# Two-layer transformer trunk with three attention groups and squared-ReLU MLP

A Trainium2 kernel in Tile, and a series of changes to it. Each change is traced through the code, then its result is given.

The kernel keeps 256 tokens of 2048 features in `x` and runs two layers as a list of weight steps: input projections, output projections, up and down matmuls. For each step `load` fetches any new weights by DMA, `split` cuts them into a rounded high part (ScalarE) and a remainder (VectorE), and `mm` issues three TensorE products per weight block into PSUM banks. In groups 0 to 6 the first two 512-column blocks of the down projection go through `strassen_steps`, which forms seven products, some of them from weights that `prep` has summed; the other columns use `mode_b` directly. The main loop looks ahead by set numbers of steps for loads, splits (one more where `fourth` is false) and preps. Tile orders reads and writes of each tile and hands out the slots of each tag in code order.

## The inputs

The reference program's inputs, by name, type and shape:

~~~text
x: float32 [1, 256, 2048]
norm_mix: float32 [2, 2048]
w_in: float32 [2, 2048, 3840]
a_sink: float32 [2, 8]
t5_table: float32 [32, 8]
b_rpb: float32 [2, 8, 15, 31]
c_q_gain: float32 [2, 64]
c_k_gain: float32 [2, 64]
out_gain_a: float32 [2, 512]
out_gain_b: float32 [2, 512]
out_gain_c: float32 [2, 1024]
w_o: float32 [2, 2048, 2048]
norm_mlp: float32 [2, 2048]
w_up: float32 [2, 2048, 8192]
w_down: float32 [2, 8192, 2048]
norm_final: float32 [2048]
~~~

## The kernel

This version passes the check below. Parts that the changes do not touch are left out, as marked.

~~~python
from collections import deque
from contextlib import ExitStack, nullcontext
import numpy as np
import concourse.bass as bass
import concourse.tile as tile
from concourse import mybir
from concourse._compat import with_exitstack
from concourse.masks import make_identity
F32 = mybir.dt.float32
F32R = mybir.dt.float32r
AF = mybir.ActivationFunctionType
ALU = mybir.AluOpType
AX = mybir.AxisListType
P = 128
D = 2048
L = 2
NT = 2
DFF = 8192
EPS = 1e-6
NEG = -1e30
NKB = D // P
IN_CHUNKS = ("qa", "kva", "kvc", "qc0", "qc1", "vb", "b0", "b1")
OUT_ORDER = "ACB"
GROUP_BLOCKS = {"A": (0, 1), "B": (2, 3), "C": (4, 5, 6, 7)}
def f(ap):
    return ap.bitcast(F32)
@with_exitstack
def tile_trunk(ctx: ExitStack, tc: tile.TileContext, x_in, w_in, w_o, w_up, w_down,
               gains, rowp, t5, rpb, gfin, cst, onehot, out):
    nc = tc.nc
    LOOK_LOAD, LOOK_SPLIT, LOOK_PREP, BUDGET = 7, 2, 5, 2.2
    N_WARM = 6
    D_X, D_S, D_SS, D_T, D_PV, D_QK, D_RQ, D_RK, D_SQ, D_R = 6.0, 6.0, 7.0, 18.0, 6.0, 6.0, 24.0, 16.0, 6.0, 4.0
    cp = ctx.enter_context(tc.tile_pool(name="cp", bufs=1))
    wp = ctx.enter_context(tc.tile_pool(name="wp", bufs=1))
    dp = ctx.enter_context(tc.tile_pool(name="dp", bufs=1))
    sp = ctx.enter_context(tc.tile_pool(name="sp", bufs=1))
    pp = ctx.enter_context(tc.tile_pool(name="pp", bufs=1, space=bass.MemoryType.PSUM))
    drp = ctx.enter_context(tc.tile_pool(name="drp", bufs=1, space=bass.MemoryType.DRAM))
    uid = [0]
    def nm(s):
        uid[0] += 1
        return f"{s}_{uid[0]}"
    def big(dt, *shape):
        return dp.tile([P, *shape], dt, tag="big", bufs=24, name=nm("big"))
    def mid(dt, *shape):
        return dp.tile([P, *shape], dt, tag="mid", bufs=6, name=nm("mid"))
    def side(*shape):
        return sp.tile([P, 1024], F32, tag="side", bufs=4, name=nm("side"))
    def spare(dt, h):
        return wp.tile([P, 2, 512], dt, tag=f"spare{h}", bufs=1, name=nm("spare"))
    def small(n):
        return sp.tile([P, n], F32, tag="small", bufs=24, name=nm("sm"))
    def mm_bank():
        return pp.tile([P, 512], F32, tag="bank", bufs=6, name=nm("mm"))
    def tr_bank():
        return pp.tile([P, 512], F32, tag="bank", bufs=6, name=nm("tr"))
    def score_banks():
        return pp.tile([P, 4, 256], F32, tag="S", bufs=1, name=nm("S"))
    ident = cp.tile([P, P], F32, name="ident")
    make_identity(nc, ident)
    gn = cp.tile([P, L, 3, NKB], F32, name="gn")
    x = cp.tile([P, NT, D], F32, name="x")
    cs = cp.tile([P, 320], F32, name="cs")
# ... lines 65 to 67 left out
    rp = cp.tile([P, L, 136], F32, name="rp")
    full = cp.tile([P, P], F32, name="full")
    nc.vector.memset(full, 1.0)
    rrow = cp.tile([P, 256], F32, name="rrow")
    mhalf = cp.tile([P, 16], F32, name="mhalf")
    nc.vector.memset(mhalf, -0.5)
    zero1 = cp.tile([P, 1], F32, name="zero1")
    nc.vector.memset(zero1, 0.0)
    negsink = cp.tile([P, L, 8], F32, name="negsink")
    avec = drp.tile([8, 512], F32, name="avec")
    ctab, stab = {}, {}
    def load_x(c0, c1):
        nc.sync.dma_start(x[:, :, c0:c1], x_in[:, c0:c1].rearrange("(t p) d -> p t d", p=P))
    def setup_loads():
        nc.sync.dma_start(cs, cst)
        nc.sync.dma_start(rp, rowp.rearrange("p (l k) -> p l k", l=L))
    def setup_tables():
        nc.vector.tensor_scalar(negsink, rp[:, :, 0:8], -1.0, None, op0=ALU.mult)
        for l in range(L):
            nc.vector.tensor_scalar(rp[:, l, 8:72], rp[:, l, 8:72], 0.125, None, op0=ALU.mult)
            for which, off in (("q", 8), ("k", 72)):
                g = rp[:, l:l + 1, off:off + 64]
                c = cp.tile([P, NT, 64], F32, name=f"ctab_{which}{l}")
                s = cp.tile([P, NT, 64], F32, name=f"stab_{which}{l}")
# ... lines 92 to 97 left out
    def setup_avec():
        t5x = cp.tile([33, 8], F32, name="t5x")
        nc.vector.memset(t5x[32:33, :], NEG)
        nc.sync.dma_start(t5x[0:32, :], t5)
        oh = dp.tile([33, 512], F32, tag="mid", bufs=6, name="oh")
        nc.sync.dma_start(oh, onehot)
        avs = dp.tile([8, 512], F32, tag="mid", bufs=6, name="avs")
        def mm():
            avp = tr_bank()
            nc.tensor.matmul(avp[0:8, :], t5x, oh, start=True, stop=True)
            nc.vector.tensor_copy(avs, avp[0:8, :])
            nc.sync.dma_start(avec, avs)
# ... lines 110 to 115 left out
    def pinned():
        es = ExitStack()
        if hook[0]:
            for ins in (last_pe[0], last_act[0]):
                if ins is not None:
                    es.enter_context(tc.issue_after(ins))
        return es
    class Piece:
        pass
    def add(fn, cost, after=(), delay=0, front=False):
        p = Piece()
        p.fn, p.cost, p.after, p.delay, p.at, p.done = fn, cost, after, delay, cur[0], None
        bgq.insert(0 if front else len(bgq), p)
        return p
    def emit(p):
        bgq.remove(p)
        cur[0] += p.cost
        p.done = cur[0]
        p.fn()
    def tick():
        cur[0] += 2.6
        spent = 0.0
        for p in list(bgq):
            if spent and spent + p.cost > BUDGET:
                break
            if any(q.done is None for q in p.after):
                continue
            t0 = max([q.done + d for q, d in zip(p.after, p.delay)]) if p.after else p.at + p.delay
            if t0 <= cur[0]:
                emit(p)
                spent += p.cost
    def need(flag):
        while flag not in flags:
            emit(bgq[0])
    def halves(rows):
        return rows.rearrange("p k (s c) -> p s k c", s=2)
    def hprep(key, gcol, j, hT, ss, done, fin_rs, queue=True):
        def sq(t):
            junk = mid(F32, 512)
            last_sq[0] = nc.scalar.activation(junk, x[:, t, j * 512:(j + 1) * 512], AF.Square, bias=zero1[:, 0:1],
                                              accum_out=ss[:, t * 4 + j:t * 4 + j + 1]).ins
            if (j, t) == (3, 1):
                fin_rs()
# ... lines 159 to 177 left out
        def p(h):
            half(h)
            flags.add((done, 2 * j + h))
        def p1():
            p(1)
            sq(0)
            sq(1)
# ... lines 185 to 188 left out
    def mean_eps(ss, n_in, scale):
        tot = small(2)
        nc.vector.tensor_reduce(tot, ss.rearrange("p (t j) -> p t j", t=2), axis=AX.X, op=ALU.add)
        ms = small(2)
        nc.vector.tensor_scalar(ms, tot, scale, EPS, op0=ALU.mult, op1=ALU.add)
        return ms
    def rsqrt(ms, n):
        r = small(n)
        nc.gpsimd.tensor_tensor(r, ms, mhalf[:, 0:n], op=ALU.pow)
        return r
    def q_transposes(src, pr0, qT):
        ps = tr_bank()
        psv = ps.rearrange("p (k t c) -> p k t c", k=2, t=NT)
# ... lines 202 to 208 left out
        for par in range(2):
            lo, hi = 64 * par, 64 * par + 64
            nc.vector.tensor_sub(qT[64:128, par::2, :], psr[lo:hi, :, :], f(qT[0:64, par::2, :]))
    def k_transposes(src, pr0, npr, kh, kl):
        ps = tr_bank()
        psv = ps.rearrange("p (k t c) -> p k t c", k=2, t=NT)
# ... lines 215 to 224 left out
    def v_split(ps, parts, t, r):
        src = [ps[:, c0:c0 + nh * 64].rearrange("p (h d) -> p h d", h=nh) for c0, nh, _ in parts]
        for s, (_, _, V) in zip(src, parts):
            nc.scalar.activation(V[:, t, :, 0, :], s, AF.Copy, scale=r)
        for s, (_, _, V) in zip(src, parts):
            nc.vector.scalar_tensor_tensor(V[:, t, :, 1, :], s, r, f(V[:, t, :, 0, :]),
                                           op0=ALU.mult, op1=ALU.subtract)
    def rope(raw, H, which, l, outs):
# ... lines 233 to 258 left out
        r = sp.tile([P, n], F32, tag="rq", bufs=3, name=nm("rq"))
# ... lines 260 to 264 left out
    def queue_unit(u, *preps):
        after = list(preps) + last_s[-1:]
        sc = add(lambda: unit_scores(u), 0.87, after=after, delay=[D_S] * len(preps) + [D_SS])
        tr = add(lambda: unit_transp(u), 0.87, after=(sc,), delay=(D_T,))
        add(lambda: unit_pv(u), 0.87, after=(tr,), delay=(D_PV,))
        last_s.append(sc)
    def unit_scores(u):
        S = score_banks()
# ... lines 273 to 310 left out
    def unit_transp(u):
        u.ph = big(F32R, 2, 512)
        u.pl = big(F32R, 2, 512)
        for kb in range(2):
            ps = tr_bank()
            for s in range(4):
                c = u.col(s)
                nc.tensor.transpose(ps[:, c * P:(c + 1) * P], u.p[:, s, kb * P:(kb + 1) * P], ident)
            nc.scalar.copy(u.ph[:, kb, :], ps)
            nc.vector.tensor_sub(u.pl[:, kb, :], ps, f(u.ph[:, kb, :]))
    def unit_pv(u):
# ... lines 322 to 337 left out
        ot = dp.tile([64, 512], F32, tag="mid", bufs=6, name=nm("ot"))
        nc.scalar.copy(ot, ps[64:128, :])
        raw = u.raw()
        for par in range(2):
            rows = slice(64 * par, 64 * par + 64)
            if u.kind == "B":
                nc.vector.tensor_add(raw[rows, u.blk, :], ps[0:64, par * 256:(par + 1) * 256],
                                     ot[:, par * 256:(par + 1) * 256])
            else:
                pv = ps.rearrange("p (h c) -> p h c", h=4)
                ov = ot.rearrange("p (h c) -> p h c", h=4)
                nc.vector.tensor_add(raw[rows, :, u.qb * P:(u.qb + 1) * P], pv[0:64, par::2, :], ov[:, par::2, :])
        if u.last:
            add(lambda: u.finish(raw), 0.0, delay=2.6, front=True)
    def mix_prep(l, grp, blk, raw, mixT, sqacc, done):
        m = big(F32R, 2, 2, 256)
# ... lines 354 to 360 left out
        nc.gpsimd.tensor_mul(sq, raw, raw)
        first = blk == GROUP_BLOCKS[grp][0]
        if first:
            acc = sp.tile([P, 256], F32, tag="sqacc", bufs=3, name=nm("sqacc"))
            sqacc[grp] = acc
            nc.gpsimd.tensor_add(acc, sq[:, 0, :], sq[:, 1, :])
        else:
            acc = sqacc[grp]
            for kk in range(2):
                nc.gpsimd.tensor_add(acc, acc, sq[:, kk, :])
        if blk == GROUP_BLOCKS[grp][-1]:
            add(lambda: mix_rs(l, grp, acc, done), 0.45, delay=D_SQ)
            flags.add(("mix", l, grp))
    def mix_rs(l, grp, acc, done):
        ps = tr_bank()
        for t in range(NT):
            nc.tensor.matmul(ps[:, t * 64:(t + 1) * 64], acc[:, t * P:(t + 1) * P], full[:, 0:64], start=True, stop=True)
        ms = small(2)
        nc.vector.tensor_scalar(ms, ps[:, 0:128].rearrange("p (t c) -> p t c", t=2)[:, :, 0],
                                1.0 / (256 * len(GROUP_BLOCKS[grp])), EPS, op0=ALU.mult, op1=ALU.add)
        done["r" + grp] = rsqrt(ms, 2)
        flags.add(("mixr", l, grp))
    steps = []
    class Step:
        def __init__(self, src, kk, n, pre, mm, fourth=True, loads=None, prep=None, raw=None, post=None):
            self.src, self.kk, self.n, self.pre, self.mm, self.fourth = src, kk, n, pre, mm, fourth
            self.loads, self.prep, self.raw, self.post = loads or [], prep, raw, post
    def mode_b(banks, h_tile, wh, wl, sub, first, last, n=512, blocks=(0, 1), lo_last=False):
        def one(t, i, part):
            kk = sub[i]
            a = h_tile[i][:, int(part == "lh"), kk, t * P:(t + 1) * P]
            return nc.tensor.matmul(banks[t][:, 0:n], a, (wl if part == "hl" else wh)[:, i, :],
                                    start=first and i == 0 and part == "hh",
                                    stop=last and i == len(sub) - 1 and part == stop).ins
        if hook[0]:
            stop = "hl"
            for part in ("hh", "lh", "hl"):
                with pinned():
                    ins = [one(t, i, part) for t in blocks for i in range(len(sub))]
                last_pe[0] = ins[-1]
                if part == "hh":
                    hook[0]()
            return
        if lo_last:
            stop = "hl"
            for part in ("hh", "lh", "hl"):
                for t in blocks:
                    for i in range(len(sub)):
                        one(t, i, part)
            return
        stop = "lh"
        for t in blocks:
            for i in range(len(sub)):
                for part in ("hh", "hl", "lh"):
                    one(t, i, part)
    state = {}
    def layer_steps(l):
        st = {"hT": [None] * 8, "ss": small(8), "mixT": [None] * 8, "sqacc": {}, "rg": {}, "V": {}, "q": {}, "k": {}}
        state[l] = st
        def rs_mix():
            st["r"] = rsqrt(mean_eps(st["ss"], 4, 1.0 / D), 2)
        def mlp_rs():
            r = rsqrt(mean_eps(st["ss2"], 4, 1.0 / D), 2)
            def rows():
                dg = mid(F32, 2, P)
                for t in range(NT):
                    nc.vector.tensor_scalar(dg[:, t, :], ident, r[:, t:t + 1], None, op0=ALU.mult)
                ps = tr_bank()
                for t in range(NT):
                    nc.tensor.matmul(ps[:, t * P:(t + 1) * P], full, dg[:, t, :], start=True, stop=True)
                nc.vector.tensor_copy(rrow, ps[:, 0:256])
                flags.add(("rrow", l))
            add(rows, 0.45, delay=D_R, front=True)
        st["rs_mix"] = rs_mix
        def proj_evac(name, banks):
            r = st["r"]
            if name in ("b0", "b1"):
                qs = big(F32, NT, 512)
                for t in range(NT):
                    nc.scalar.activation(qs[:, t, :], banks[t], AF.Copy, scale=r[:, t:t + 1])
                qT, kh, kl = big(F32R, 4, 256), big(F32R, 4, 256), big(F32R, 4, 256)
                pq = add(lambda: q_transposes(qs, 0, qT), 0.45, delay=D_QK)
                i = int(name[1])
                pk = add(lambda: k_transposes(qs, 2, 2, kh, kl), 0.45, after=(pq,), delay=(2.6,))
                for u in range(2):
                    queue_unit(b_unit(l, st, 4 * i + 2 * u, qT, kh, kl), pq, pk)
            elif name == "vb":
                V = [big(F32R, NT, 4, 2, 64) for _ in range(2)]
                st["V"]["B"] = V
                for t in range(NT):
                    v_split(banks[t], [(0, 4, V[0]), (256, 4, V[1])], t, r[:, t:t + 1])
            elif name == "kvc":
                raw = mid(F32, NT, 4, 64)
                V = big(F32R, NT, 4, 2, 64)
# ... lines 455 to 460 left out
                def outs(t, a, b):
                    nc.gpsimd.tensor_add(ks[:, t, :].rearrange("p (h d) -> p h d", h=4), a, b)
# ... lines 463 to 472 left out
                def outs(t, a, b):
                    nc.gpsimd.tensor_add(qs[:, t, :].rearrange("p (h d) -> p h d", h=8), a, b)
# ... lines 475 to 493 left out
            else:
                ks = mid(F32, NT, P)
                V = mid(F32R, NT, 2, 2, 64)
# ... lines 497 to 506 left out
        for name in IN_CHUNKS:
# ... lines 508 to 512 left out
            for k in range(nst):
                src = w_in[l, ti]
                ti += 1
                def pre(k=k, nk=nk):
                    need((("mix", l), (k * nk + nk - 1) // 2))
                def mm(wh, wl, k=k, nk=nk, nst=nst, n=n, box=box, name=name):
                    if k == 0:
                        box["b"] = [mm_bank(), mm_bank()]
                    hts = [halves(st["hT"][(k * nk + i) // 2]) for i in range(nk)]
                    mode_b(box["b"], hts, wh, wl, [(k * nk + i) % 2 for i in range(nk)], k == 0, k == nst - 1, n)
                    if k == nst - 1:
                        proj_evac(name, box["b"])
                steps.append(Step(src, nk, n, pre, mm))
        st["hT2"], st["ss2"] = [None] * 8, small(8)
        i = 0
        for grp in OUT_ORDER:
            blks = GROUP_BLOCKS[grp]
            for j in range(4):
                box = {}
                for bi, blk in enumerate(blks):
                    src = w_o[l, i]
                    i += 1
                    def pre(grp=grp):
                        need(("mix", l, grp))
                    def mm(wh, wl, grp=grp, j=j, bi=bi, blk=blk, nb=len(blks), box=box):
                        if bi == 0:
                            box["b"] = [mm_bank(), mm_bank()]
                        mode_b(box["b"], [st["mixT"][blk]] * 2, wh, wl, [0, 1], bi == 0, bi == nb - 1)
                        if bi == nb - 1:
                            need(("mixr", l, grp))
                            r = st["rg"]["r" + grp]
                            for t in range(NT):
                                xs = x[:, t, j * 512:(j + 1) * 512]
                                nc.vector.scalar_tensor_tensor(xs, box["b"][t], r[:, t:t + 1], xs,
                                                               op0=ALU.mult, op1=ALU.add)
                            if grp == OUT_ORDER[-1]:
                                hprep(l, 2, j, st["hT2"], st["ss2"], ("mlp", l), mlp_rs)
                    steps.append(Step(src, 2, 512, pre, mm))
        uT, sT = {}, {}
        def up_steps(g):
            out_, evacs = [], []
            for q in range(4 * g, 4 * g + 4):
                box = {}
                def evac(q=q, box=box):
                    need(("rrow", l))
                    a = mid(F32, 2, 256)
                    for i in range(2):
                        nc.scalar.copy(a[:, i, :], box["b"][i][:, 256:512])
                        nc.vector.tensor_add(a[:, i, :], a[:, i, :], box["b"][i][:, 0:256])
                    nc.vector.scalar_tensor_tensor(
                        a, a, 0.0, rrow.rearrange("p (o c) -> p o c", o=1).to_broadcast([P, 2, 256]),
                        op0=ALU.max, op1=ALU.mult)
                    nc.scalar.activation(a, a, AF.Square, bias=zero1[:, 0:1])
                    u = big(F32R, 2, 2, 256)
                    nc.scalar.copy(u[:, 0], a)
                    nc.vector.tensor_sub(u[:, 1], a, f(u[:, 0]))
                    uT[q] = u
                    if q < 28:
                        sums_of(q, a)
                for s in range(4):
                    def pre(s=s):
                        need((("mlp", l), 2 * s + 1))
                    def mm(wh, wl, s=s, q=q, box=box, evac=evac):
                        if s == 0:
                            box["b"] = [mm_bank(), mm_bank()]
                        for kk in range(4):
                            ht = st["hT2"][2 * s + kk // 2][:, kk % 2, :]
                            for fs in range(2):
                                nc.tensor.matmul(box["b"][fs], wh[:, kk, fs * P:(fs + 1) * P], ht,
                                                 start=s == 0 and kk == 0, stop=False, skip_group_check=True)
                        for kk in range(4):
                            ht = st["hT2"][2 * s + kk // 2][:, kk % 2, :]
                            for fs in range(2):
                                nc.tensor.matmul(box["b"][fs][:, 0:256], wl[:, kk, fs * P:(fs + 1) * P], ht[:, 0:256],
                                                 start=False, stop=s == 3 and kk == 3, skip_group_check=True)
                        if s == 3 and q > 0:
                            evac()
                    out_.append(Step(w_up[l, q * 4 + s], 4, 256, pre, mm, fourth=False,
                                     post=evacs[0] if (q, s) == (1, 0) else None))
                    if s == 0:
                        evacs.append(evac)
            return out_
        def sums_of(q, a):
            v = a.rearrange("p k (t c) -> p (k t) c", t=2)
            sm = mid(F32, 4, P)
            a11, a21, a12 = v[:, 0, :], v[:, 1, :], v[:, 2, :]
            nc.vector.tensor_sub(sm[:, 0:2, :], v[:, 0:4:3, :], v[:, 1:2, :].to_broadcast([P, 2, P]))
            nc.vector.scalar_tensor_tensor(sm[:, 2, :], sm[:, 1, :], -1.0, a11, op0=ALU.mult, op1=ALU.subtract)
            nc.vector.scalar_tensor_tensor(sm[:, 3, :], sm[:, 2, :], -1.0, a12, op0=ALU.mult, op1=ALU.subtract)
            t = big(F32R, 2, 4, P)
            nc.scalar.copy(t[:, 0], sm)
            nc.vector.tensor_sub(t[:, 1], sm, f(t[:, 0]))
            sT[q] = t
        def down_steps(g, js):
            out_ = []
            for j in js:
                box = {}
                for k in range(4):
                    def mm(wh, wl, j=j, k=k, box=box):
                        if k == 0:
                            box["b"] = [mm_bank(), mm_bank()]
                            box["w"] = []
                        final = l == L - 1 and g == 7 and j == 3
                        hts = [uT[4 * g + k]] * 2
                        mode_b(box["b"], hts, wh, wl, [0, 1], k == 0, k == 3, blocks=(0,) if final else (0, 1),
                               lo_last=g < 7)
                        box["w"].append((hts, wh, wl))
                        if k < 3:
                            return
                        def evac(t):
                            xs = x[:, t, j * 512:(j + 1) * 512]
                            nc.vector.tensor_add(xs, xs, box["b"][t])
                        if final:
                            evac(0)
                            final_block(0)
                            tail = [mm_bank(), mm_bank()]
                            for c in range(2):
                                cols = slice(c * 256, c * 256 + 256)
                                for i, (hts, vh, vl) in enumerate(box["w"]):
                                    mode_b([None, tail[c]], hts, vh[:, :, cols], vl[:, :, cols], [0, 1],
                                           i == 0, i == 3, n=256, blocks=(1,))
                                xs = x[:, 1, 1536 + c * 256:1792 + c * 256]
                                nc.vector.tensor_add(xs, xs, tail[c][:, 0:256])
                                square_cols(1, 1536 + c * 256, 256, fin["ss"][:, 7 + c:8 + c])
                            final_block(1)
                            return
                        evac(0)
                        evac(1)
                        if g == 7:
                            layer_end(l, j)
                    out_.append(Step(w_down[l, (g * 4 + j) * 4 + k], 2, 512, None, mm, fourth=g == 7))
            return out_
        def strassen_steps(g):
            raw, t2, box = {}, {}, {}
            def src(par, j, h):
                return w_down[l, g * 16 + (par * 2 + j) * 2 + h]
            def left(name, q):
                if name[0] == "A":
                    t, kk = int(name[1]) - 1, int(name[2]) - 1
                    return [uT[q][:, i, kk, t * P:(t + 1) * P] for i in range(2)]
                return [sT[q][:, i, "3124".index(name[1]), :] for i in range(2)]
            def evac(bank, t, j, sign):
                xs = x[:, t, j * 512:(j + 1) * 512]
                op = nc.vector.tensor_add if sign > 0 else nc.vector.tensor_sub
                op(xs, xs, bank)
            plan = [("P1", "A11", "a", True, (0, 0, 1)), ("P6", "S2", "a", False, (1, 0, 1)),
                    ("P7", "S3", "d", True, (1, 1, -1)), ("P5", "S1", "a", False, (1, 1, -1)),
                    ("P3", "S4", "a", False, (0, 1, -1)), ("P2", "A12", "b", True, (0, 0, 1)),
                    ("P4", "A22", "d", False, (1, 0, 1))]
            out_ = []
            for name, lf, bk, fresh, dst in plan:
                for h in range(2):
                    def mm(wh, wl, name=name, lf=lf, bk=bk, fresh=fresh, dst=dst, h=h):
                        if (name, h) == ("P1", 0):
                            pair = score_banks().rearrange("p (b i) n -> p b (i n)", i=2)
                            box["a"], box["d"] = pair[:, 0], pair[:, 1]
                        if (name, h) == ("P2", 0):
                            box["b"] = mm_bank()
                        o = box[bk]
                        ops = [left(lf, 2 * h + i + 4 * g) for i in range(2)]
                        for a, w in ((0, wh), (1, wh), (0, wl)):
                            for i in range(2):
                                nc.tensor.matmul(o, ops[i][a], w[:, i, :], skip_group_check=True,
                                                 start=fresh and h == 0 and i == 0 and a == 0 and w is wh,
                                                 stop=h == 1 and i == 1 and w is wl)
                        if h == 1:
                            evac(o, *dst)
                    loads, prep, get = [], None, None
                    if name == "P1":
                        loads = [(("B11", h), src(0, 0, h), lambda h=h: spare(F32, h))]
                        get = lambda h=h: raw["B11", h]
                    elif name == "P6":
                        loads = [(("B12", h), src(0, 1, h), None), (("B22", h), src(1, 1, h), None)]
                        def prep(h=h):
                            nc.vector.tensor_add(raw["B11", h], raw["B11", h], raw["B12", h])
                            t2[h] = big(F32, 2, 512)
                            nc.vector.tensor_add(t2[h], raw["B22", h], raw["B11", h])
                        get = lambda h=h: t2[h]
                    elif name == "P7":
                        def prep(h=h):
                            nc.vector.tensor_add(raw["B12", h], raw["B12", h], raw["B22", h])
                        get = lambda h=h: raw["B12", h]
                    elif name == "P5":
                        get = lambda h=h: raw["B11", h]
                    elif name == "P3":
                        get = lambda h=h: raw["B22", h]
                    elif name == "P2":
                        loads = [(("B21", h), src(1, 0, h), None)]
                        get = lambda h=h: raw["B21", h]
                    else:
                        def prep(h=h):
                            nc.vector.tensor_add(t2[h], raw["B21", h], t2[h])
                        get = lambda h=h: t2[h]
                    stp = Step(None, 2, 512, None, mm, fourth=False, prep=prep, raw=get,
                               loads=[(raw, k, v, w) for k, v, w in loads])
                    out_.append(stp)
            return out_
        steps.extend(up_steps(0))
        for g in range(7):
            ss = down_steps(g, (2, 3)) + up_steps(g + 1)
            hs = strassen_steps(g)
            order = [0, 0]
            for p_ in range(7):
                order += [1, 0, 1] + ([0, 0] + [0] * (p_ in (1, 3, 5)) if p_ < 6 else [])
            assert order.count(0) == len(ss) and order.count(1) == len(hs), (order.count(0), order.count(1))
            steps.extend(hs.pop(0) if o else ss.pop(0) for o in order)
        steps.extend(down_steps(7, range(4)))
    def layer_end(l, j):
        if l + 1 < L:
            st = state[l + 1]
            hprep(l + 1, 0, j, st["hT"], st["ss"], ("mix", l + 1), st["rs_mix"])
        else:
            final_chunk(j)
    fin = {}
    def final_chunk(j):
        if not fin:
            fin["ss"] = small(9)
            fin["g"] = [big(F32, 1024) for _ in range(2)]
            for h in range(2):
                nc.sync.dma_start(fin["g"][h], gfin[:, h * 1024:(h + 1) * 1024])
        for t in range(NT):
            square(j, t)
            xs = x[:, t, j * 512:(j + 1) * 512]
            nc.gpsimd.tensor_mul(xs, xs, fin["g"][j // 2][:, (j % 2) * 512:(j % 2) * 512 + 512])
    def square(j, t):
        square_cols(t, j * 512, 512, fin["ss"][:, t * 4 + j:t * 4 + j + 1])
    def square_cols(t, c, n, acc):
        junk = mid(F32, 512)
        nc.scalar.activation(junk[:, 0:n], x[:, t, c:c + n], AF.Square, bias=zero1[:, 0:1], accum_out=acc)
# ... lines 742 to 756 left out
    def bias_a(kv):
        pair = []
        for h in range(2):
            tb = side()[:, 0:768].rearrange("p (h k) -> p h k", h=2)
            nc.sync.dma_start(tb, bass.AP(tensor=avec.tensor, offset=avec.offset + (kv * 4 + 2 * h) * 512,
                                          ap=[[1, P], [512, 2], [1, 384]]))
            pair.append(tb)
        return pair
    def g_unit(l, st, kind, kv, qb, qT, kh, kl, V, bias=None, rq=None):
        u = Unit()
        u.rq = rq
# ... lines 768 to 773 left out
        def raw():
            if key not in st:
                st[key] = mid(F32, 2, 256)
            return st[key]
        u.raw = raw
        blk = kv + GROUP_BLOCKS[kind][0]
        u.finish = lambda r: mix_prep(l, kind, blk, r, st["mixT"], st["sqacc"], st["rg"])
        return u
    def b_unit(l, st, h0, qT, kh, kl):
        u = Unit()
        u.kind, u.l, u.qT, u.kh, u.kl = "B", l, qT, kh, kl
        hq = h0 % 4
        u.slot = lambda s: (hq + s % 2, hq + s % 2, s // 2)
        u.col = lambda s: (s % 2) * 2 + s // 2
        u.vh = [hq, hq + 1]
        tc_ = big(F32, 2, 6, 64)
        for h in range(2):
            tb = side()
            for rr in range(2):
                off = ((l * 8 + h0 + h) * 15 + rr + 4) * 127
                nc.sync.dma_start(tb[64 * rr:64 * rr + 64, 0:699], bass.AP(
                    tensor=rpb.tensor, offset=rpb.offset + off, ap=[[1, 64], [1, 699]]))
            nc.gpsimd.tensor_add(tc_[:, h], tb[:, 0:762].rearrange("p (a b) -> p a b", b=127)[:, :, 0:64],
                                 mask_b.rearrange("p (o d) -> p o d", o=1).to_broadcast([P, 6, 64]))
        tf = tc_.rearrange("p h a b -> p h (a b)")
        u.bias = lambda b: tf[:, :, b * P:b * P + 256][:, :, ::-1]
        blk = h0 // 4
        key = ("raw", "B", blk)
        u.blk = (h0 // 2) % 2
        u.last = u.blk == 1
        def raw():
            if key not in st:
                st[key] = mid(F32, 2, 256)
            return st[key]
        u.raw = raw
        u.V = st["V"]["B"][h0 // 4]
        u.finish = lambda r: mix_prep(l, "B", blk + GROUP_BLOCKS["B"][0], r, st["mixT"], st["sqacc"], st["rg"])
        return u
    for l in range(L):
        layer_steps(l)
    raw_t, hi_t, lo_t = {}, {}, {}
    fourth = [0]
    def load(i, halves=False):
        s = steps[i]
        for d, key, src, make in s.loads:
            w = make() if make else side().rearrange("p (k n) -> p k n", k=2)
            nc.sync.dma_start(w, src.rearrange("p (k n) -> p k n", k=2))
            d[key] = w
        if s.src is None:
            return
        w = wp.tile([P, s.kk, s.n], F32, tag="wraw", bufs=5, name=nm("wraw"))
        src = s.src.rearrange("p (k n) -> p k n", k=s.kk)
        for part in ([slice(0, 1), slice(1, 2)] if halves else [slice(0, s.kk)]):
            nc.sync.dma_start(w[:, part], src[:, part])
        raw_t[i] = w
    def split(i):
        s = steps[i]
        w = s.raw() if s.raw else raw_t.pop(i)
        fourth[0] += s.fourth
        if s.fourth and fourth[0] % 4 == 0:
            h, lo = [spare(F32R, e).rearrange("p k n -> p (k n)").rearrange("p (k n) -> p k n", k=s.kk) for e in range(2)]
        else:
            h = wp.tile([P, s.kk, s.n], F32R, tag="whi", bufs=3, name=nm("whi"))
            lo = wp.tile([P, s.kk, s.n], F32R, tag="wlo", bufs=3, name=nm("wlo"))
        for part in ([slice(0, 1), slice(1, 2)] if i < 1 else [slice(0, s.kk)]):
            act = nc.scalar.copy(h[:, part], w[:, part]).ins
            last_lo[0] = nc.vector.tensor_sub(lo[:, part], w[:, part], f(h[:, part])).ins
        last_act[0] = act
        hi_t[i], lo_t[i] = h, lo
    st0 = state[0]
    nl = ns = npr = 0
    warm = cp.tile([P, 512], F32R, name="warm")
    nc.vector.memset(f(warm), 0.0)
    wb = mm_bank()
    for _ in range(N_WARM):
        nc.tensor.matmul(wb, warm[:, 0:P], warm, start=True, stop=True)
    load_x(0, 256)
    nc.scalar.dma_start(gn, gains.rearrange("p (l k b) -> p l k b", l=L, k=3))
    load(0, halves=True)
    for i in range(1, 8):
        load_x(i * 256, (i + 1) * 256)
        if i < 5:
            load(i)
    nl = 5
    prep = [hprep(0, 0, j, st0["hT"], st0["ss"], ("mix", 0), st0["rs_mix"], queue=False) for j in range(4)]
    prep[0][0](0)
    with tc.issue_after(last_pe[0]):
        for _ in range(N_WARM - 2):
            last_pe[0] = nc.tensor.matmul(wb, warm[:, 0:P], warm, start=True, stop=True).ins
    with tc.issue_after(last_act[0]):
        split(0)
    ns = 1
    for i, s in enumerate(steps):
        while nl < min(len(steps), i + LOOK_LOAD):
            load(nl)
            nl += 1
        if s.pre:
            s.pre()
        if i < 8:
            def between(i=i):
                todo = [lambda: split(i + 1)] + [lambda: prep[(i + 1) // 2][0]((i + 1) % 2)] * (i < 7)
                for fn in todo if i else todo[::-1]:
                    with pinned():
                        fn()
                for j, t in ([((i - 1) // 2, (i - 1) % 2)] if i else []) + ([(3, 1)] if i == 7 else []):
                    with pinned():
                        prep[j][1](t)
                    last_act[0] = last_sq[0]
            hook[0] = between
            ns = i + 2
        while ns < min(len(steps), i + LOOK_SPLIT + (not s.fourth)):
            split(ns)
            ns += 1
        while npr < min(len(steps), i + LOOK_PREP):
            if steps[npr].prep:
                steps[npr].prep()
            npr += 1
        s.mm(hi_t.pop(i), lo_t.pop(i))
        hook[0] = None
        if s.post:
            s.post()
        if i == 2:
            setup_loads()
# ... lines 897 to 901 left out
def _bucket_onehot():
    rel = 255 - np.arange(512)
    n = np.abs(rel)
    nf = np.maximum(n, 1).astype(np.float32)
    large = 8 + (np.log(nf / np.float32(8)) / np.float32(np.log(16.0)) * np.float32(8) + np.float32(1e-5)).astype(np.int32)
    large = np.minimum(large, 15)
    b = np.where(rel > 0, 16, 0) + np.where(n < 8, n, large)
    b = np.where(n <= 128, b, 32)
    return (np.arange(33)[:, None] == b[None, :]).astype(np.float32)
def _consts():
    c = np.zeros((P, 320), np.float32)
    tok = np.arange(256)
    freqs = np.float32(10000.0) ** (-np.arange(0, 32, 2, dtype=np.float32) / np.float32(32))
    for t in range(NT):
        tk = tok[t * P:(t + 1) * P]
        for ax, pos in ((0, tk // 64), (1, tk % 64)):
            ang = pos.astype(np.float32)[:, None] * freqs[None, :]
            co, si = np.cos(ang.astype(np.float64)), np.sin(ang.astype(np.float64))
            o = t * 64 + ax * 32
# ... lines 921 to 943 left out
def _pack(w, nk):
    K, n = w.shape
    return w.reshape(K // (P * nk), nk, P, n).transpose(0, 2, 1, 3).reshape(K // (P * nk), P, nk * n)
def _pack_down(w, g):
    plain = [_pack(w[:, j * 512:(j + 1) * 512], 2) for j in range(4)]
    if g < 7:
        b = w.reshape(8, P, D)
        plain[0:2] = [np.stack([b[[4 * h + par, 4 * h + par + 2], :, j * 512:(j + 1) * 512].transpose(1, 0, 2).reshape(P, 1024)
                                for j in range(2) for h in range(2)]) for par in range(2)]
    return np.concatenate(plain)
# ... lines 954 to 981 left out
_ORDER = ["x", "w_in", "w_o", "w_up", "w_down", "gains", "rowp", "t5", "rpb", "gfin", "cst", "onehot"]
_OUTS = [((256, D), "float32")]
def _build(nc, packed):
    from concourse import mybir as _mybir
    args, arrays = [], {}
    for name in _ORDER:
        a = packed[name]
        arrays[f"in_{name}_dram"] = a
        args.append(nc.dram_tensor(f"in_{name}_dram", a.shape, _mybir.dt.from_np(a.dtype), kind="ExternalInput").ap())
    for i, (shape, dtype) in enumerate(_OUTS):
        dt = _mybir.dt.from_np(np.dtype(dtype))
        args.append(nc.dram_tensor(f"out_{i}_dram", shape, dt, kind="ExternalOutput").ap())
# ... lines 994 to 996 left out
def kernel(**inputs):
    import concourse.bacc as _bacc
    from concourse.bass_utils import run_bass_kernel_spmd as _run
    nc = _bacc.Bacc("TRN2", target_bir_lowering=False, num_devices=1)
    arrays = _build(nc, _pack_inputs(inputs))
    r = _run(nc, [arrays], core_ids=[0])
    return r.results[0]["out_0_dram"].reshape(1, 256, D)
~~~

## The check

Each version is built for the chip and then run in the instruction-level simulator with its race detector on. The run must end, and the outputs must be finite and agree with the reference within bounds. A version can fail by a data race (a PSUM bank conflict among them), a semaphore race, a deadlock, NaN or inf, wrong values, a read of memory that it has not written, or a refusal by the build. The simulator fills memory that was never written with NaN and refuses most reads of bytes that still belong to an earlier tile. Tile gives a tile its slot at its first write; tiles of one tag take their slots in the order in which the code first writes them, while other ready work may be reordered; a deadlock over slots is found when the kernel is built.

## Change 1, to the kernel above

~~~diff
--- before.py
+++ after.py
@@ -385,7 +385,7 @@
         def __init__(self, src, kk, n, pre, mm, fourth=True, loads=None, prep=None, raw=None, post=None):
             self.src, self.kk, self.n, self.pre, self.mm, self.fourth = src, kk, n, pre, mm, fourth
             self.loads, self.prep, self.raw, self.post = loads or [], prep, raw, post
-    def mode_b(banks, h_tile, wh, wl, sub, first, last, n=512, blocks=(0, 1), lo_last=False):
+    def mode_b(banks, h_tile, wh, wl, sub, first, last, n=512, blocks=(0, 1)):
         def one(t, i, part):
             kk = sub[i]
             a = h_tile[i][:, int(part == "lh"), kk, t * P:(t + 1) * P]
@@ -400,13 +400,6 @@
                 last_pe[0] = ins[-1]
                 if part == "hh":
                     hook[0]()
-            return
-        if lo_last:
-            stop = "hl"
-            for part in ("hh", "lh", "hl"):
-                for t in blocks:
-                    for i in range(len(sub)):
-                        one(t, i, part)
             return
         stop = "lh"
         for t in blocks:
@@ -614,8 +607,7 @@
                             box["w"] = []
                         final = l == L - 1 and g == 7 and j == 3
                         hts = [uT[4 * g + k]] * 2
-                        mode_b(box["b"], hts, wh, wl, [0, 1], k == 0, k == 3, blocks=(0,) if final else (0, 1),
-                               lo_last=g < 7)
+                        mode_b(box["b"], hts, wh, wl, [0, 1], k == 0, k == 3, blocks=(0,) if final else (0, 1))
                         box["w"].append((hts, wh, wl))
                         if k < 3:
                             return
@@ -669,12 +661,13 @@
                         if (name, h) == ("P2", 0):
                             box["b"] = mm_bank()
                         o = box[bk]
-                        ops = [left(lf, 2 * h + i + 4 * g) for i in range(2)]
-                        for a, w in ((0, wh), (1, wh), (0, wl)):
-                            for i in range(2):
-                                nc.tensor.matmul(o, ops[i][a], w[:, i, :], skip_group_check=True,
-                                                 start=fresh and h == 0 and i == 0 and a == 0 and w is wh,
-                                                 stop=h == 1 and i == 1 and w is wl)
+                        for i in range(2):
+                            a_h, a_l = left(lf, 2 * h + i + 4 * g)
+                            nc.tensor.matmul(o, a_h, wh[:, i, :], start=fresh and h == 0 and i == 0, stop=False,
+                                             skip_group_check=True)
+                            nc.tensor.matmul(o, a_h, wl[:, i, :], start=False, stop=False, skip_group_check=True)
+                            nc.tensor.matmul(o, a_l, wh[:, i, :], start=False, stop=h == 1 and i == 1,
+                                             skip_group_check=True)
                         if h == 1:
                             evac(o, *dst)
                     loads, prep, get = [], None, None
@@ -881,7 +874,7 @@
                     last_act[0] = last_sq[0]
             hook[0] = between
             ns = i + 2
-        while ns < min(len(steps), i + LOOK_SPLIT + (not s.fourth)):
+        while ns < min(len(steps), i + LOOK_SPLIT):
             split(ns)
             ns += 1
         while npr < min(len(steps), i + LOOK_PREP):
~~~

The change drops `mode_b`'s `lo_last` ordering, issues the `strassen_steps` matmuls as high-high, high-low, low-high for each `i`, and shortens the `split` lookahead for steps with `fourth` false. Two things are to be checked: whether each accumulation still starts and stops on its first and last matmul in its bank, and whether every `split` still reads `B11`, `B12`, `B22` and `t2` at the intended stage of the in-place `prep` additions.

Without a hook `mode_b` now runs, per bank, hh, hl, lh for each `i`. Start needs `i == 0` and hh, the loop's first matmul; stop needs the last `i` and lh, its last. A plain down bank takes 24 matmuls over `k` 0 to 3, opened and closed once. A Strassen product has 12: start falls on `a_h` by `wh` at `h == 0 and i == 0`, only for P1, P7 and P2, which open banks a, d and b; stop falls on `a_l` by `wh` at `h == 1 and i == 1`. These are first and last in issue order.

`split(n)` is now emitted in iteration n-1 and step n's `prep` in iteration n-4, after that iteration's splits, so preps through n+2 precede `split(n)`. Within `order`, P1 stands at 2 and 4, P6 at 7 and 9, P7 at 13 and 15, P5 at 18 and 20, P4 at 35 and 37. P1's splits follow preps only through 4 and 6, so `B11` is still raw. P6's follow preps through 9 and 11, so `t2` lacks P4's addition. `B12` changes only in P7's prep, `B22` never, and P5 wants P6's changed `B11`. Each read meets its stage.

Verdict: it passes the check.

Result: the version passed the check.

## Change 2, on top of change 1

This one passes the check and is taken as given; a later change starts from it.

~~~diff
--- before.py
+++ after.py
@@ -637,7 +637,7 @@
         def strassen_steps(g):
             raw, t2, box = {}, {}, {}
             def src(par, j, h):
-                return w_down[l, g * 16 + (par * 2 + j) * 2 + h]
+                return w_down[l, (g * 4 + 2 * par + j) * 4 + h] if False else w_down[l, g * 16 + (par * 2 + j) * 2 + h]
             def left(name, q):
                 if name[0] == "A":
                     t, kk = int(name[1]) - 1, int(name[2]) - 1
~~~

## Change 3, on top of change 2

~~~diff
--- before.py
+++ after.py
@@ -47,8 +47,8 @@
         return dp.tile([P, *shape], dt, tag="mid", bufs=6, name=nm("mid"))
     def side(*shape):
         return sp.tile([P, 1024], F32, tag="side", bufs=4, name=nm("side"))
-    def spare(dt, h):
-        return wp.tile([P, 2, 512], dt, tag=f"spare{h}", bufs=1, name=nm("spare"))
+    def spare(dt):
+        return wp.tile([P, 2, 512], dt, tag="spare", bufs=2, name=nm("spare"))
     def small(n):
         return sp.tile([P, n], F32, tag="small", bufs=24, name=nm("sm"))
     def mm_bank():
@@ -580,11 +580,13 @@
                                                  start=False, stop=s == 3 and kk == 3, skip_group_check=True)
                         if s == 3 and q > 0:
                             evac()
-                    out_.append(Step(w_up[l, q * 4 + s], 4, 256, pre, mm, fourth=False,
-                                     post=evacs[0] if (q, s) == (1, 0) else None))
-                    if s == 0:
-                        evacs.append(evac)
+                    out_.append(Step(w_up[l, q * 4 + s], 4, 256, pre, mm, fourth=g == 0,
+                                     post=evac if (q, s) == (1, 0) else None))
+            if g == 0:
+                out_[4].post, out_[3].post = first_evac(out_[3]), None
             return out_
+        def first_evac(step):
+            return step.mm.__defaults__[-1]
         def sums_of(q, a):
             v = a.rearrange("p k (t c) -> p (k t) c", t=2)
             sm = mid(F32, 4, P)
@@ -672,7 +674,7 @@
                             evac(o, *dst)
                     loads, prep, get = [], None, None
                     if name == "P1":
-                        loads = [(("B11", h), src(0, 0, h), lambda h=h: spare(F32, h))]
+                        loads = [(("B11", h), src(0, 0, h), spare)]
                         get = lambda h=h: raw["B11", h]
                     elif name == "P6":
                         loads = [(("B12", h), src(0, 1, h), None), (("B22", h), src(1, 1, h), None)]
@@ -809,7 +811,7 @@
     def load(i, halves=False):
         s = steps[i]
         for d, key, src, make in s.loads:
-            w = make() if make else side().rearrange("p (k n) -> p k n", k=2)
+            w = spare(F32) if make else side().rearrange("p (k n) -> p k n", k=2)
             nc.sync.dma_start(w, src.rearrange("p (k n) -> p k n", k=2))
             d[key] = w
         if s.src is None:
@@ -824,7 +826,7 @@
         w = s.raw() if s.raw else raw_t.pop(i)
         fourth[0] += s.fourth
         if s.fourth and fourth[0] % 4 == 0:
-            h, lo = [spare(F32R, e).rearrange("p k n -> p (k n)").rearrange("p (k n) -> p k n", k=s.kk) for e in range(2)]
+            h, lo = [spare(F32R).rearrange("p k n -> p (k n)").rearrange("p (k n) -> p k n", k=s.kk) for _ in range(2)]
         else:
             h = wp.tile([P, s.kk, s.n], F32R, tag="whi", bufs=3, name=nm("whi"))
             lo = wp.tile([P, s.kk, s.n], F32R, tag="wlo", bufs=3, name=nm("wlo"))
~~~

The change merges the two `spare` tags into one with two buffers, marks the first group's up steps `fourth`, and fetches the first `evac` through `mm.__defaults__`. Two things are to be checked: whether `out_[4].post` is the `evac` of `q` 0, run once after its banks are complete, and whether each `spare` tile's slot can be freed by work that does not wait for that tile, given the order of `load` and `split`.

`out_[3]` is the step with `q` 0 and `s` 3, and the last default of its `mm` is that `evac`. The tuple assignment puts it in `out_[4].post`; `mm` calls `evac` only for `q > 0`, so it runs once, one step after its banks close. This place holds.

Count steps from the first up step. Sixteen K blocks make 8 steps per 512-column chunk or 4 per 256-column chunk, and `w_o` adds 32, so `fourth[0]` arrives at a multiple of four and step 15 takes two `spare` tiles. P1 stands at 18 and 20. `load` runs six ahead: the two `B11` tiles take both slots in iterations 12 and 14, before `split(15)` in iteration 14.

The `B11` slots free only after P5's splits, steps 34 and 36, and before them P6's preps, which add `B11` into `t2`. `t2` and `uT[3]` are both `big` tiles, and tiles of one tag are first written in code order: `uT[3]` by the `evac` of iteration 15, `t2` by the preps of iterations 19 and 21. So `t2` waits for `uT[3]`. `uT[3]` needs step 15's matmuls, which need the `spare` tiles. The circle closes.

Verdict: it deadlocks.

Result: the version deadlocked.

~~~text
DeadlockException: Deadlock detected!
Tile side_835_4239 (needed by I-4240, InstDMACopy from kernel.py::815) is waiting for a slot of tag 'side' of pool 'sp' (bufs=4); all of that tag's slots are held by side_760_3831, side_761_3833, side_768_3864, side_769_3866.
Tile spare_746_3752 (needed by I-3754, InstTensorCopy from kernel.py::834) is waiting for a slot of tag 'spare' of pool 'wp' (bufs=2); all of that tag's slots are held by spare_737_3704, spare_745_3750.
Tile wraw_787_3953 (needed by I-3954, InstDMACopy from kernel.py::822) is waiting for a slot of tag 'wraw' of pool 'wp' (bufs=5); all of that tag's slots are held by wraw_724_3621, wraw_764_3851, wraw_773_3887, wraw_776_3900, wraw_780_3923.
If the tiles on a line above must be live at the same time, raise bufs= for their tag or give some of them another tag.
[cut]
~~~

## Change 4, on top of change 1

~~~diff
--- before.py
+++ after.py
@@ -580,11 +580,13 @@
                                                  start=False, stop=s == 3 and kk == 3, skip_group_check=True)
                         if s == 3 and q > 0:
                             evac()
-                    out_.append(Step(w_up[l, q * 4 + s], 4, 256, pre, mm, fourth=False,
-                                     post=evacs[0] if (q, s) == (1, 0) else None))
-                    if s == 0:
-                        evacs.append(evac)
+                    out_.append(Step(w_up[l, q * 4 + s], 4, 256, pre, mm, fourth=g == 0,
+                                     post=evac if (q, s) == (1, 0) else None))
+            if g == 0:
+                out_[4].post, out_[3].post = first_evac(out_[3]), None
             return out_
+        def first_evac(step):
+            return step.mm.__defaults__[-1]
         def sums_of(q, a):
             v = a.rearrange("p k (t c) -> p (k t) c", t=2)
             sm = mid(F32, 4, P)
~~~

The change marks the first group's up steps `fourth` and takes the first deferred `evac` from `mm.__defaults__` instead of `evacs[0]`. Two things are to be checked: whether the `spare0` and `spare1` writes in `split` for those steps can get their slots, given when `load` first writes `B11` there, and whether `out_[4].post` ends as the `evac` bound to `q` 0 and its own `box`.

Number the up steps of group 0 from 0 to 15. Every `w_in` chunk has 8 steps (512 columns) or 4 (256), and `w_o` has 32, so `fourth[0]` starts here at a multiple of four and steps 3, 7, 11 and 15 write `spare0` and `spare1`. P1 stands at 18 and 20; `load`, six ahead, writes its two `B11` tiles there in iterations 12 and 14. `split(15)` follows in iteration 14 and finds `spare0`, with its single slot, held.

`B11` for `h` 0 is last read by P5's split, step 34. Before that, P6's prep in iteration 19 adds it into `t2`, a `big` tile. Tiles of one tag are first written in code order, and `uT[3]`, also a `big` tile, stands ahead of `t2`, in iteration 15. `uT[3]` comes from the `evac` after the matmuls of step 15, whose weights wait for `spare0`. No member can move.

`out_[3].mm.__defaults__[-1]` is the `evac` of `q` 0 with its own `box`, and it lands in `out_[4].post`. That place holds, but the build stops on the slots.

Verdict: it deadlocks.

Result: the version deadlocked.

~~~text
DeadlockException: Deadlock detected!
Tile side_835_4239 (needed by I-4240, InstDMACopy from kernel.py::815) is waiting for a slot of tag 'side' of pool 'sp' (bufs=4); all of that tag's slots are held by side_760_3831, side_761_3833, side_768_3864, side_769_3866.
Tile spare_746_3752 (needed by I-3754, InstTensorCopy from kernel.py::834) is waiting for a slot of tag 'spare0' of pool 'wp' (bufs=1); all of that tag's slots are held by spare_737_3704.
Tile wraw_787_3953 (needed by I-3954, InstDMACopy from kernel.py::822) is waiting for a slot of tag 'wraw' of pool 'wp' (bufs=5); all of that tag's slots are held by wraw_724_3621, wraw_764_3851, wraw_773_3887, wraw_776_3900, wraw_780_3923.
If the tiles on a line above must be live at the same time, raise bufs= for their tag or give some of them another tag.
[cut]
~~~

## Change 5, on top of change 1

~~~diff
--- before.py
+++ after.py
@@ -580,7 +580,7 @@
                                                  start=False, stop=s == 3 and kk == 3, skip_group_check=True)
                         if s == 3 and q > 0:
                             evac()
-                    out_.append(Step(w_up[l, q * 4 + s], 4, 256, pre, mm, fourth=False,
+                    out_.append(Step(w_up[l, q * 4 + s], 4, 256, pre, mm, fourth=g == 0,
                                      post=evacs[0] if (q, s) == (1, 0) else None))
                     if s == 0:
                         evacs.append(evac)
~~~

The change sets `fourth` true for the up steps of group 0, so that every fourth such split writes `spare0` and `spare1` instead of `whi` and `wlo`. Two things are to be checked: whether the two-by-512 `spare` tile viewed with `k=s.kk` holds the four-by-256 weights in the order `mm` reads, and whether those splits and the `B11` loads can each obtain their single slot in code order.

A `spare` tile has 2 by 512, or 1,024, contiguous elements per partition. The rearrange with `k=s.kk` makes it 4 by 256, the shape of `w` in `wraw`, so `wh[:, kk, fs * P:(fs + 1) * P]` reads the element that `split` put there. The view holds.

Count steps from the first up step. The chunks of `w_in` give 8 or 4 steps each and `w_o` gives 32, so the counter enters at a multiple of four and step 15 is a spare step. P1 sits at 18 and 20, and `load` reaches six ahead: `B11` takes `spare0` in iteration 12 and `spare1` in iteration 14, where `split(15)` comes later and waits.

`spare0` is freed once P5's split at step 34, and before it P6's prep in iteration 19, have read `B11`. That prep writes `t2`, a `big` tile, and tiles of one tag are first written in code order. `uT[3]`, also a `big` tile, is written by the `evac` of iteration 15, ahead of `t2`. `uT[3]` is produced only after step 15's matmuls, which read the tile that waits for `spare0`. Nothing in this ring can release a slot.

Verdict: it deadlocks.

Result: the version deadlocked.

~~~text
DeadlockException: Deadlock detected!
Tile side_835_4239 (needed by I-4240, InstDMACopy from kernel.py::813) is waiting for a slot of tag 'side' of pool 'sp' (bufs=4); all of that tag's slots are held by side_760_3831, side_761_3833, side_768_3864, side_769_3866.
Tile spare_746_3752 (needed by I-3754, InstTensorCopy from kernel.py::832) is waiting for a slot of tag 'spare0' of pool 'wp' (bufs=1); all of that tag's slots are held by spare_737_3704.
Tile wraw_787_3953 (needed by I-3954, InstDMACopy from kernel.py::820) is waiting for a slot of tag 'wraw' of pool 'wp' (bufs=5); all of that tag's slots are held by wraw_724_3621, wraw_764_3851, wraw_773_3887, wraw_776_3900, wraw_780_3923.
If the tiles on a line above must be live at the same time, raise bufs= for their tag or give some of them another tag.
[cut]
~~~

## Change 6, to the kernel above

~~~diff
--- before.py
+++ after.py
@@ -557,8 +557,8 @@
                     need(("rrow", l))
                     a = mid(F32, 2, 256)
                     for i in range(2):
-                        nc.scalar.copy(a[:, i, :], box["b"][i][:, 256:512])
-                        nc.vector.tensor_add(a[:, i, :], a[:, i, :], box["b"][i][:, 0:256])
+                        nc.scalar.copy(a[:, 1 - i, :], box["b"][i][:, 256:512])
+                        nc.vector.tensor_add(a[:, 1 - i, :], a[:, 1 - i, :], box["b"][i][:, 0:256])
                     nc.vector.scalar_tensor_tensor(
                         a, a, 0.0, rrow.rearrange("p (o c) -> p o c", o=1).to_broadcast([P, 2, 256]),
                         op0=ALU.max, op1=ALU.mult)
~~~

The change makes the up `evac` write the sum from bank `box["b"][i]` into half `1 - i` of `a` instead of half `i`. Two things are to be checked: whether the `rrow` scaling, broadcast over both halves, remains right for each half of `a`, and whether each half of `uT[q]` and `sT[q]` meets the `w_down` rows of the same hidden units in `mode_b` and `strassen_steps`.

`rrow` has one value per token, and `to_broadcast([P, 2, 256])` repeats the same 256 values over both halves of `a`. The clamp, scaling and square act element by element, so either half receives the right factors. This place holds.

The sum from `box["b"][0]` now sits in `a[:, 1]`, and `u` copies that order into `uT[q]`. In `down_steps` `mode_b` gets `sub` as `[0, 1]`: activation half `i` meets `wh[:, i, :]`, which `_pack` filled with rows 128·i to 128·i+127 of the 256 belonging to `q`. The weights have not moved, so half 0 now carries the units of rows 128 to 255 and half 1 those of rows 0 to 127.

In `strassen_steps`, `left` picks half 0 for A11 and half 1 for A12, and `_pack_down` stacks row blocks `4 * h + par` and `4 * h + par + 2`, half `par` of two successive `q`. `sums_of` builds S1 to S4 from the same swapped `a`. Every 256-unit block multiplies other units' rows, in both layers and all columns of `x`; the output is wrong.

Verdict: it gives wrong values.

Result: the version gave wrong values.

~~~text
output 0 (1, 256, 2048): relative error 1.208e+00 (under 2e-2 is asked for); farthest at (0, 138, 1644): 7.697647571563721 for -8.80646800994873
~~~

## Change 7, to the kernel above

~~~diff
--- before.py
+++ after.py
@@ -629,7 +629,7 @@
                             for c in range(2):
                                 cols = slice(c * 256, c * 256 + 256)
                                 for i, (hts, vh, vl) in enumerate(box["w"]):
-                                    mode_b([None, tail[c]], hts, vh[:, :, cols], vl[:, :, cols], [0, 1],
+                                    mode_b([None, tail[c]], hts, vh[:, :, cols], vl[:, :, cols], [1, 0],
                                            i == 0, i == 3, n=256, blocks=(1,))
                                 xs = x[:, 1, 1536 + c * 256:1792 + c * 256]
                                 nc.vector.tensor_add(xs, xs, tail[c][:, 0:256])
~~~

The change passes `[1, 0]` instead of `[0, 1]` as `sub` to the `mode_b` calls that fill the two `tail` banks in the last down step. Two things are to be checked: whether the start and stop flags still fall on the first and last matmul into each `tail` bank, and whether the activation half chosen by `sub[i]` matches the weight rows in `vh[:, i]` and `vl[:, i]`.

In `mode_b` start tests `first and i == 0 and part == "hh"` and stop tests `i == len(sub) - 1` with lh; neither looks at the value in `sub`. Each `tail` bank gets four calls of six matmuls, 24 in all, opened by the first call (`i == 0` of `enumerate`) and closed by the fourth. The flags hold.

Inside `one`, `kk = sub[i]` selects the activation half, while the weight slice stays at index `i`. Both entries of `hts` are the same `uT` tile. With `[1, 0]`, half 1 of each `uT[28 + k]` multiplies `vh[:, 0]` and `vl[:, 0]`, and half 0 multiplies slice 1. For `g` 7 `_pack_down` keeps the plain `_pack` order, so slice `i` holds rows 128·i to 128·i+127 of the 256 for that `q`. All 256 hidden units of every `k` meet another unit's rows.

The wrong sums are added to `x[:, 1, 1536 + c * 256:1792 + c * 256]`, tokens 128 to 255 and columns 1536 to 2047, and `square_cols` then sums their squares into `fin["ss"]`. Those outputs are wrong.

Verdict: it gives wrong values.

Result: the version gave wrong values.

~~~text
output 0 (1, 256, 2048): relative error 1.040e-01 (under 2e-2 is asked for); farthest at (0, 162, 1836): -5.436287879943848 for -9.109267234802246
~~~
